# A change to a kernel

A Trainium2 kernel in Tile. Each change is traced through the code before it is run; then its result is given, and at the end why.

## The inputs

From the reference program:

~~~python
D_MODEL = 1024
BATCH = 1
SEQ = 2048
DEPTH = 1
MIX_WIDTH = D_MODEL
ATTN_WIDTH = MIX_WIDTH // 2
LRU_WIDTH = MIX_WIDTH - ATTN_WIDTH
HEAD_DIM = 64
N_ATTN_HEADS = ATTN_WIDTH // HEAD_DIM
LRU_BLOCK = 64
N_LRU_BLOCKS = LRU_WIDTH // LRU_BLOCK
CONV_WIDTH = 4
LRU_C = 8.0
ROPE_THETA = 500000.0
ROPE_DIMS = HEAD_DIM // 4
DILATED_PATTERNS = ((128, 1), (512, 4), (2048, 16))
D_FF = 4 * D_MODEL
IN_COLS = 3 * ATTN_WIDTH + 2 * LRU_WIDTH
EPS = 1e-6
NEG = -1e30
kernel_name = "hybrid_rglru_dilated_attn_adaln_block"
_drawn_inputs = setup_inputs
def setup_inputs(seed: int = 0) -> dict:
    key = jax.random.key(seed)
    ks = jax.random.split(key, 24)
    f32 = jnp.float32
    def nrm(k, shape, scale):
        return jax.random.normal(k, shape, f32) * scale
    x = nrm(ks[0], (BATCH, SEQ, D_MODEL), 1.0)
    c = nrm(ks[1], (BATCH, D_MODEL), 1.0)
    offsets = jax.random.randint(ks[2], (BATCH, 1), 0, 1024, dtype=jnp.int32)
    positions = (offsets + jnp.arange(SEQ, dtype=jnp.int32)[None, :]).astype(jnp.int32)
    w_ada = nrm(ks[3], (DEPTH, D_MODEL, 6 * D_MODEL), 0.5 * D_MODEL ** -0.5)
    b_ada = nrm(ks[4], (DEPTH, 6 * D_MODEL), 0.02)
    norm1_g = 1.0 + nrm(ks[5], (DEPTH, D_MODEL), 0.02)
    w_in = nrm(ks[6], (DEPTH, D_MODEL, IN_COLS), D_MODEL ** -0.5)
    conv_w = nrm(ks[7], (DEPTH, CONV_WIDTH, LRU_WIDTH), CONV_WIDTH ** -0.5)
    conv_b = nrm(ks[8], (DEPTH, LRU_WIDTH), 0.02)
    lru_wa = nrm(ks[9], (DEPTH, 2, N_LRU_BLOCKS, LRU_BLOCK, LRU_BLOCK), LRU_BLOCK ** -0.5)
    lru_ba = nrm(ks[10], (DEPTH, 2, LRU_WIDTH), 0.02)
    lru_wx = nrm(ks[11], (DEPTH, 2, N_LRU_BLOCKS, LRU_BLOCK, LRU_BLOCK), LRU_BLOCK ** -0.5)
    lru_bx = nrm(ks[12], (DEPTH, 2, LRU_WIDTH), 0.02)
    u = jax.random.uniform(ks[13], (DEPTH, 2, LRU_WIDTH), f32, 0.9, 0.999)
    a0 = u ** (1.0 / LRU_C)
    lru_lam = jnp.log(a0) - jnp.log1p(-a0)
    attn_out_g = 1.0 + nrm(ks[14], (DEPTH, ATTN_WIDTH), 0.02)
    lru_out_g = 1.0 + nrm(ks[15], (DEPTH, LRU_WIDTH), 0.02)
    w_out = nrm(ks[16], (DEPTH, MIX_WIDTH, D_MODEL), MIX_WIDTH ** -0.5)
    norm2_g = 1.0 + nrm(ks[17], (DEPTH, D_MODEL), 0.02)
    w_ff1 = nrm(ks[18], (DEPTH, D_MODEL, D_FF), D_MODEL ** -0.5)
    w_ff2 = nrm(ks[19], (DEPTH, D_FF, D_MODEL), D_FF ** -0.5)
    final_g = 1.0 + nrm(ks[20], (D_MODEL,), 0.02)
    return {"x": x, "c": c, "positions": positions, "w_ada": w_ada, "b_ada": b_ada,
            "norm1_g": norm1_g, "w_in": w_in, "conv_w": conv_w, "conv_b": conv_b,
            "lru_wa": lru_wa, "lru_ba": lru_ba, "lru_wx": lru_wx, "lru_bx": lru_bx,
            "lru_lam": lru_lam, "attn_out_g": attn_out_g, "lru_out_g": lru_out_g,
            "w_out": w_out, "norm2_g": norm2_g, "w_ff1": w_ff1, "w_ff2": w_ff2,
            "final_g": final_g}
def setup_inputs(seed=0):
    import zlib
    import numpy as np
    out = dict(_drawn_inputs(seed))
    spreads = {}
    factors = {'norm1_g': 8.0,
     'conv_b': 4.441,
     'lru_ba': 45.1,
     'lru_bx': 39.175,
     'attn_out_g': 122.305,
     'lru_out_g': 122.836,
     'norm2_g': 18.597,
     'final_g': 27.966}
    for name, (base, spread) in spreads.items():
        noise = np.random.default_rng([zlib.crc32(name.encode()), seed]).standard_normal(out[name].shape)
        drawn = base * np.exp(spread * noise) if base else spread * noise
        out[name] = __import__('jax').numpy.asarray(drawn.astype(out[name].dtype))
    for name, factor in factors.items():
        out[name] = (out[name] * factor).astype(out[name].dtype)
    return out
~~~

## The kernel

This version passes the check below. Parts that the changes do not touch are left out, as marked.

~~~python
from contextlib import ExitStack, contextmanager
import numpy as np
import concourse.bass as bass
import concourse.tile as tile
from concourse import mybir
from concourse._compat import with_exitstack
F32 = mybir.dt.float32
F32R = mybir.dt.float32r
BF16 = mybir.dt.bfloat16
I32 = mybir.dt.int32
AF = mybir.ActivationFunctionType
ALU = mybir.AluOpType
AX = mybir.AxisListType
P = 128
S = 2048
D = 1024
NT = S // P
NH = 8
HD = 64
DFF = 4096
# ... lines 21 to 44 left out
def block_kernel(ctx: ExitStack, tc, x, vecs, pos, w_ada, b_ada, fg, w_in, lwa, lwx, w_out, w1, w2, cst, out):
    nc = tc.nc
    V, G, A, T, SY = nc.vector, nc.gpsimd, nc.scalar, nc.tensor, nc.sync
    cp = ctx.enter_context(tc.tile_pool(name="cp", bufs=1))
    sx = ctx.enter_context(tc.tile_pool(name="sx", bufs=1))
    stage = ExitStack()
    sb = [stage.enter_context(tc.tile_pool(name="sb", bufs=1))]
    ps = ctx.enter_context(tc.tile_pool(name="ps", bufs=1, space=bass.MemoryType.PSUM))
    dr = ctx.enter_context(tc.tile_pool(name="dr", bufs=1, space=bass.MemoryType.DRAM))
    BUFS = {"hT": 8, "L8": 6, "wh": 4, "r4": 4, "st": 6, "t2": 8, "bc": 2}
    PBUFS = {"mm": 3, "tr": 2, "g": 3}
    cnt = [0]
    def sbt(tag, shape, dt=F32):
        cnt[0] += 1
        return (sx if tag in ("L8", "st") else sb[0]).tile(list(shape), dt, tag=tag, name=f"{tag}_{cnt[0]}", bufs=BUFS[tag])
    def pst(tag, shape=(P, 512), dt=F32):
        cnt[0] += 1
        return ps.tile(list(shape), dt, tag=tag, name=f"p{tag}_{cnt[0]}", bufs=PBUFS[tag])
    def drt(name, shape, dt=F32):
        return dr.tile(list(shape), dt, tag=name, name=name)
    def cpt(name, shape, dt=F32):
        return cp.tile(list(shape), dt, tag=name, name=name)
    def f(ap):
        return ap.bitcast(F32)
    def mm(o, l, r, st, sp):
        T.matmul(o, l, r, start=st, stop=sp, skip_group_check=True)
    def rnd(eng, o, i):
        if eng is A:
            A.activation(o, i, AF.Copy)
        elif eng is V:
            V.tensor_copy(o, i)
        else:
            G.tensor_scalar(o, i, 1.0, None, ALU.mult)
    ck = cpt("ck", (P, C_KEEP))
    SY.dma_start(ck, cst[:, 0:C_KEEP])
    vr = sbt("t2", (P, P))
    G.memset(vr, 0.0)
    SY.dma_start(vr[0:V_ROWS], vecs)
    ident = ck[:, C_ID:C_ID + P]
    perm = ck[:, C_PM:C_PM + P]
    identb = cpt("identb", (P, P), BF16)
    mb1 = cpt("mb1", (P, 256), BF16)
    mb2 = cpt("mb2", (P, 256), BF16)
    ones = cpt("ones", (P, P))
    V.memset(ones, 1.0)
    junk = cpt("junk", (P, 1024), BF16)
    pc = pst("tr")
    T.transpose(pc[:, 0:P], vr, ident)
    vc = cpt("vc", (P, P))
    V.tensor_copy(vc, pc[:, 0:P])
    sc = cpt("sc", (P, 8))
    A.activation(sc, vc[:, V_C:V_C + 8], AF.Tanh, scale=0.5)
    V.scalar_tensor_tensor(sc, sc, 1.0, vc[:, V_C:V_C + 8], ALU.add, ALU.mult)
    V.tensor_scalar(sc, sc, 0.5, None, ALU.mult)
    Dbc = [drt(f"Dbc{i}", (P, D)) for i in range(2)]
    Dxr = [drt(f"Dxr{j}", (P, S + 8)) for j in range(4)]
    Dh = [[drt(f"Dh{g}_{i}", (P, S)) for i in range(4)] for g in range(2)]
    Dcs = drt("Dcs", (P, 2, 2, 512))
    Dq = [[drt(f"D{n}{i}", (NH, HD, S)) for i in range(2)] for n in "qk"]
    Dv = drt("Dv", (NH, S, HD))
    Dg = [drt(f"Dg{j}", (P, S)) for j in range(4)]
    Drec = [drt(f"Drec{i}", (4, P, S)) for i in range(2)]
    Dat = [drt(f"Dat{i}", (4, P, S)) for i in range(2)]
# ... lines 108 to 114 stand in the diff
    onr = sbt("L8", (2, S))
    G.memset(onr, 1.0)
    hooks = []
    def later(fn, k=1):
        hooks.append([k, fn])
    def tick():
        for h in hooks:
            h[0] -= 1
        due = [h for h in hooks if h[0] <= 0]
        hooks[:] = [h for h in hooks if h[0] > 0]
        for _, fn in due:
            fn()
    side = []
    def step(n=1):
        tick()
        for _ in range(n):
            side[:] = [g for g in side if run(g, 1)]
    def flush():
        while hooks or side:
            step()
    def run(g, n=10 ** 9):
        for _ in range(n):
            if next(g, "end") == "end":
                return False
        return True
    def ada(v, tag):
        acc = sbt(tag, (P, D))
        nxt = None
        for k in range(5):
            t, nxt = nxt, None
            if k < 4:
                nxt = sbt("L8", (P, 2, D))
                SY.dma_start(nxt, w_ada[256 * k:256 * (k + 1), v * D:(v + 1) * D].rearrange("(k p) c -> p k c", p=P))
            if t is not None:
# ... lines 149 to 157 left out
    def ada_cols(v, acc, dst, g_col=None):
        pc = pst("tr")
# ... lines 160 to 164 left out
        if g_col is not None:
            V.scalar_tensor_tensor(dst, dst, 1.0, vc[:, g_col:g_col + 8], ALU.add, ALU.mult)
    def ada_rows(v, acc, i):
        br = sbt("t2", (1, 512)), sbt("t2", (1, 512))
        for hf in range(2):
            SY.dma_start(br[hf], b_ada[v:v + 1, hf * 512:(hf + 1) * 512])
        for hf in range(2):
            s = slice(hf * 512, (hf + 1) * 512)
            p_ = pst("g")
            T.matmul(p_, ones, acc[:, s], start=True, stop=False, skip_group_check=True)
            T.matmul(p_, ones[0:1, :], br[hf], start=False, stop=True, skip_group_check=True)
            t = sbt("st", (P, 512))
            A.activation(t, p_, AF.Copy)
            SY.dma_start(Dbc[i][:, s], t)
    gs1, sh1, gs2, sh2 = (cpt(n, (P, 8)) for n in ("gs1", "sh1", "gs2", "sh2"))
    def more_ada():
        for v, fin in ((4, lambda a: ada_cols(4, a, gs2, V_N2)), (3, lambda a: ada_cols(3, a, sh2)),
                       (2, lambda a: ada_rows(2, a, 0)), (5, lambda a: ada_rows(5, a, 1))):
            acc = None
            for acc in ada(v, "bc"):
# ... lines 185 to 187 left out
        SY.dma_start(dst, bass.AP(tensor=src.tensor, offset=src.offset, ap=[[0, P], [1, n]]))
    def wraw(src):
        raw = sbt("r4", (P, D))
        SY.dma_start(raw, src)
        return raw
    def wsplit(raw, hi_eng, lo_eng, col=None, row=None, tag="wh", row_eng=G):
        if row is not None and col is not None:
            V.scalar_tensor_tensor(raw, raw, col, row, ALU.mult, ALU.mult)
        elif row is not None:
            row_eng.tensor_tensor(raw, raw, row, ALU.mult)
        w = sbt(tag, (P, 2, D), F32R)
        rnd(hi_eng, w[:, 0, :], raw)
        for c in range(2) if lo_eng is G else ():
            cs = slice(512 * c, 512 * (c + 1))
            G.tensor_tensor(w[:, 1, cs], raw[:, cs], f(w[:, 0, cs]), ALU.subtract)
        if lo_eng is V:
            V.tensor_tensor(w[:, 1, :], raw, f(w[:, 0, :]), ALU.subtract)
        return w
    QC, KCOL, VC, XR, GR = (list(range(4 * i, 4 * i + 4)) for i in range(5))
    wjobs = XR + GR + XR + GR + 2 * (QC + KCOL + VC)
    wraws, wready = [], []
    def rawfill(n):
        for _ in range(n):
            if wjobs:
                c = wjobs.pop(0)
                wraws.append((c, wraw(w_in[c])))
    def wfill(n):
        for _ in range(n):
            if not wraws:
                rawfill(1)
            if wraws:
                c, raw = wraws.pop(0)
                w = wsplit(raw, V, G)
                wready.append(w.rearrange("p s (k c) -> p s k c", k=2 if c in VC else 8))
# ... lines 222 to 229 left out
    G.memset(mhalf, -0.5)
    def rstd_g(get, n, out_=None, apart=False):
        rs_n[0] += 1
        v_, y, z = (cp.tile([P, 1], F32, tag=f"r{t}", name=f"r{t}{rs_n[0]}", bufs=8) for t in "vyz")
        V.tensor_scalar(v_, get, 1.0 / n, EPS, ALU.mult, ALU.add)
        yield y
        G.tensor_tensor(y, v_, mhalf[:, 0:1], ALU.pow)
# ... lines 237 to 248 left out
    def tr_bank(ts, k, tag="tr"):
        p_ = pst(tag)
# ... lines 251 to 260 left out
    def tr_evac(hT, k, p_, gs, sh):
        hi = hT[k // 4][:, k % 4, :]
# ... lines 263 to 281 left out
        A.activation(junk, t, AF.Square, accum_out=ss)
        rs = rstd_from(ss, D)
        V.tensor_scalar(t, t, rs[:, 0:1], None, ALU.mult)
    def proj(pt, w, hT):
        n = 0
        for k in range(8):
            hi, lo = hT[k // 4][:, k % 4, :], hT[2 + k // 4][:, k % 4, :]
# ... lines 289 to 311 left out
        A.activation(s1, s1, AF.Tanh, scale=0.7978845608028654 * 0.044715)
# ... lines 313 to 315 left out
    def evac_qk(n):
        def evac(u, g, pt):
            cs = slice(512 * g, 512 * (g + 1))
            scale = 0.125 if n == 0 else 1.0
# ... lines 320 to 348 left out
    for _ in range(3):
# ... lines 350 to 381 left out
    bld = build(xs, hTs[3], gs1, sh1)
# ... lines 383 to 389 left out
    for cols, evac in ((XR, evac_xr), (GR, evac_gr)):
        for e in units(cols, (2, 3), evac):
# ... lines 392 to 406 left out
            if n == 14:
                h0 = hTs[2]
                hTs[0] = new_hT()
                bld = build(xs, hTs[0], gs1, sh1)
# ... lines 411 to 447 left out
    bld = build(xs, hTs[1], gs1, sh1)
# ... lines 449 to 485 left out
    def lru_load(j):
# ... lines 487 to 491 left out
        raw = sbt("t2", (P, 2, 2, 64))
# ... lines 493 to 497 left out
    def lru(j, ld, nxt):
        xr, raw, wg = ld
        for b in range(2):
            s = slice(64 * b, 64 * b + 64)
            r4 = raw[s].rearrange("p d k o -> p (d k) o")
# ... lines 503 to 505 left out
        hi = sbt("L8", (P, S), F32R)
        lo = sbt("L8", (P, S), F32R)
# ... lines 508 to 522 left out
        for i in range(4):
            work = []
            for d, n in ((0, i), (1, 3 - i)):
# ... lines 526 to 528 left out
                for kd in range(2):
                    pg = pst("g")
                    wi = 2 * d + kd
                    mm(pg, wg[:, 0, wi], hi[:, cs], True, False)
                    mm(pg, wg[:, 0, wi], lo[:, cs], False, False)
                    mm(pg, wg[:, 1, wi], hi[:, cs], False, True)
                    t = sbt("t2", (P, 512))
                    A.activation(t, pg, AF.Tanh, scale=0.5, bias=hb[:, 8 * kd + 4 * d + j:8 * kd + 4 * d + j + 1])
                    th.append(t)
                tr, ti = th
                a = sbt("t2", (P, 512))
                A.activation(a, tr, AF.Exp, scale=k_, bias=k_)
                q = sbt("t2", (P, 512))
                k2_ = lk2[:, 4 * d + j:4 * d + j + 1]
                A.activation(q, tr, AF.Exp, scale=k2_, bias=k2_)
                A.activation(tr, tr, AF.Tanh, scale=k_, bias=k_)
                work.append((d, cs, a, tr, ti, q))
                yield 3.2
            for d, cs, a, tr, ti, q in work:
                V.scalar_tensor_tensor(tr, q, 1.0, tr, ALU.add, ALU.mult)
                V.scalar_tensor_tensor(ti, ti, 1.0, xc[:, cs], ALU.add, ALU.mult)
            yield 2.4
            for d, cs, a, tr, ti, q in work:
                A.activation(tr, tr, AF.Sqrt, scale=-1.0)
            yield 3.2
            for d, cs, a, tr, ti, q in work:
                V.scalar_tensor_tensor(ti, ti, 0.5, tr, ALU.mult, ALU.mult)
# ... lines 556 to 562 left out
            if i >= 2:
                for d, cs, a, tr, ti, q in work:
                    G.tensor_tensor(H[:, cs], H[:, cs], q, ALU.add)
            yield 2.4
        g_ = sbt("L8", (P, S), F32R)
        SY.dma_start(f(g_), Dg[j])
        yield 2.5
        for n in range(4):
# ... lines 571 to 573 left out
            G.tensor_tensor(H[:, cs].bitcast(F32R), H[:, cs], f(g_[:, cs]), ALU.subtract)
# ... lines 575 to 579 left out
    def all_lru():
        nxt = [lru_load(0)]
        for j in range(4):
            yield from lru(j, nxt.pop(0), nxt)
    def v_half(ws, g, i, s, pt):
        hT = hTs[g]
        if pt is None:
            pt = pst("mm")
        ts = slice(i * P, (i + 1) * P)
        for k in range(4 * s, 4 * s + 4):
            w = ws[k // 2]
            hi, lo = hT[k // 4][:, k % 4, ts], hT[2 + k // 4][:, k % 4, ts]
            for n, (l, r) in enumerate(((hi, w[:, 0, k % 2]), (hi, w[:, 1, k % 2]), (lo, w[:, 0, k % 2]))):
                mm(pt, l, r, k == 0 and n == 0, k == 7 and n == 2)
        if s == 0:
            return pt
        vt = sbt("st", (P, NH, HD))
        A.activation(vt, pt.rearrange("p (h d) -> p h d", h=NH), AF.Copy)
# ... lines 598 to 616 left out
        hTs[g] = new_hT()
        for i in range(4):
            SY.dma_start(f(hTs[g][i]).rearrange("p k t -> p (k t)"), Dh[g - 2][i])
    def wout_units(r0, gcol, tag):
        row = sbt("bc", (P, D))
        SY.dma_start(row, Dbc[0])
        ws = []
        for k in range(4):
            raw = wraw(w_out[r0 + k * P:r0 + (k + 1) * P, :])
            ws.append(wsplit(raw, V, G, col=vc[:, gcol + k:gcol + k + 1], row=row, tag=tag))
            yield ws
    def wout_load(t, Dsrc, st_=None, apart=False):
        if st_ is None:
            st_ = sbt("r4", (P, 2, 4, P), F32R)
        ts = slice(t * P, (t + 1) * P)
        for j0, j1 in ((0, 3), (3, 4)) if apart else ((0, 4),):
            for i in range(2):
                SY.dma_start(f(st_[:, i, j0:j1]), Dsrc[i][j0:j1, :, ts].rearrange("j p t -> p j t"))
        return st_[:, 0], st_[:, 1]
    def wout_tile(st_, ws, evac):
        bk = []
        for hf in range(2):
            pt = pst("mm")
            cs = slice(512 * hf, 512 * (hf + 1))
            n = 0
            for k in range(4):
                for l, r in ((st_[0][:, k], ws[k][:, 0, cs]), (st_[0][:, k], ws[k][:, 1, cs]),
                             (st_[1][:, k], ws[k][:, 0, cs])):
                    mm(pt, l, r, n == 0, n == 11)
                    n += 1
            bk.append((hf, cs, pt))
        for b in bk:
# ... lines 649 to 655 stand in the diff
        sm = sbt("st", (P, 4, P))
        V.tensor_tensor(sm, f(o[1][0]), f(o[1][1]), ALU.add)
        yield
        A.activation(sm, sm, AF.Square)
        yield
        V.tensor_tensor(sm[:, 0:2], sm[:, 0:2], sm[:, 2:4], ALU.add)
        V.tensor_tensor(sm[:, 0], sm[:, 0], sm[:, 1], ALU.add)
        yield
        pq = pst("g")
        T.matmul(pq[:, 0:1], sm[:, 0], ones[:, 0:1], start=True, stop=True)
        for o[2] in rstd_g(pq[:, 0:1], 512):
            yield
        o[3] = True
    def out_l(t):
        o = lx.pop(t)
        xt = o[0]
        def evac(hf, cs, pt):
            while not o[3]:
                step()
            V.scalar_tensor_tensor(xt[:, cs], pt, o[2][:, 0:1], xt[:, cs], ALU.mult, ALU.add)
        wout_tile(o[1], wl, evac)
        later(lambda: SY.dma_start(Dxl[t], xt), 1)
    mk = sbt("st", (P, 512))
    SY.dma_start(mk, cst[:, C_MK:C_MK + 512])
    V.tensor_copy(identb, ident)
    V.tensor_copy(mb1, mk[:, 0:256])
    V.tensor_copy(mb2, mk[:, 256:512])
    mw1 = mb1.unsqueeze(1).to_broadcast((P, 2, 256))
    mw2 = mb2.unsqueeze(1).to_broadcast((P, 2, 256))
    mw3 = mb1[:, 64:192].unsqueeze(1).to_broadcast((P, 4, 128))
    class Head:
        pass
    def load_head(h, tag="hT"):
        H = Head()
        H.h, H.v = h, [None] * 3
        H.QA, H.QB, H.KA, H.KB = (sbt(tag, (P, S), F32R) for _ in range(4))
# ... lines 692 to 695 left out
        G.memset(f(H.QB)[64:66], 0.0)
        H.mc = cp.tile([P, 48], F32, tag="mc", name=f"mc{h}", bufs=2)
        return H
    def load_v(H, tag="L8", parts=(0, 1, 2)):
        h = H.h
        for i in parts:
            v = H.v[i] = sbt(tag, (P, 16, 66))
            G.memset(v[:, :, 64:65], 1.0)
            G.memset(v[:, :, 65:66], 0.0)
# ... lines 705 to 710 left out
    def clip(lo, n, step=1):
        a, b = max(lo, 0), min(lo + 256, n)
        return a, b, a - lo
    def maxpass(H):
        QA, QB, KA, KB, mc = H.QA, H.QB, H.KA, H.KB, H.mc
        def bank(p_, blocks):
            for e, (q0, qs, k0, ks, nk, off, idx) in enumerate(blocks):
                qsl = slice(q0, q0 + qs * 127 + 1, qs)
                ksl = slice(k0, k0 + ks * (nk - 1) + 1, ks)
                mm(p_[:, e, 0:nk], QA[:, qsl], KA[:, ksl], True, False)
                mm(p_[:, e, 0:nk], QB[0:66, qsl], KB[0:66, ksl], False, True)
            for e, (q0, qs, k0, ks, nk, off, idx) in enumerate(blocks):
                V.tensor_tensor_reduce(junk[:, 0:nk], p_[:, e, 0:nk], mb1[:, off:off + nk], 1.0, -3e38, ALU.add,
                                       ALU.max, mc[:, idx:idx + 1])
        for i in range(8):
            bl = []
            for qt in (2 * i, 2 * i + 1):
                a, b, off = clip(128 * qt - 64, S)
                bl.append((128 * qt, 1, a, 1, b - a, off, qt))
            bank(pst("tr", (P, 2, 256)), bl)
            yield
        for c in range(4):
            for mh in range(2):
                bl = []
                for m in (2 * mh, 2 * mh + 1):
                    a, b, off = clip(128 * m - 64, 512)
                    bl.append((512 * m + c, 4, 4 * a + c, 4, b - a, off, 16 + 4 * c + m))
                bank(pst("tr", (P, 2, 256)), bl)
                yield
        for c in range(4):
            bank(pst("tr", (P, 4, 128)), [(r, 16, r, 16, 128, 64, 32 + r) for r in range(c, 16, 4)])
            yield
    def mrows(H):
        mc = H.mc
        R2 = sbt("st", (P, 4, 32, 4))
# ... lines 746 to 748 left out
        R3 = sbt("st", (P, 8, 16))
# ... lines 750 to 752 left out
        p_ = pst("tr", (P, 4, 128))
        T.transpose(p_[0:16, 0], mc[:, 0:16], ident)
        for m in range(4):
            T.matmul(p_[0:16, 1], ck[:, C_S2 + 16 * m:C_S2 + 16 * m + 16],
                     R2[:, m].rearrange("p a c -> p (a c)"), start=(m == 0), stop=(m == 3), skip_group_check=True)
        T.matmul(p_[0:16, 2], ck[:, C_S3:C_S3 + 16], R3.rearrange("p a r -> p (a r)"), start=True, stop=True,
                 skip_group_check=True)
        yield
        M = cp.tile([16, 128], F32, tag="M", name=f"M{H.h}", bufs=1)
        V.tensor_reduce(M, p_[0:16, 0:3].rearrange("p x t -> p t x"), AX.X, ALU.max)
        mh = cp.tile([16, 128], F32R, tag="mh", name=f"mh{H.h}", bufs=1)
        ml = cp.tile([16, 128], F32R, tag="ml", name=f"ml{H.h}", bufs=1)
        yield
        A.activation(mh, M, AF.Copy, scale=-1.0)
        yield
        V.scalar_tensor_tensor(ml, M, -1.0, f(mh), ALU.mult, ALU.subtract)
        yield
        for i, s in enumerate((mh, ml)):
            SY.dma_start(f(H.QB)[64 + i:65 + i, :].rearrange("o (r t) -> o r t", t=128), f(s))
    def softmax_bank(pS):
        pf = sbt("t2", (P, 512))
        A.activation(pf, pS, AF.Exp)
        return pf
    def pv_mm(o, v, p_, first):
        mm(o[0:66], v, p_, first, True)
    def attend(H):
# ... lines 779 to 787 left out
        bank = {}
        def pv1(i, pf):
            for e in range(2):
                kt = 2 * i + e
                a, b, off = clip(128 * kt - 64, S)
                for g in range(4):
                    lo, hi = max(a, 512 * g), min(b, 512 * (g + 1))
# ... lines 795 to 817 left out
        def pv2(cm, pf):
# ... lines 819 to 821 left out
            for e in range(2):
                m = 2 * mh + e
                lo, hi = max(32 * m - 16, 0), min(32 * m + 48, 128)
# ... lines 825 to 834 left out
        for c in range(4):
            for mh in range(2):
# ... lines 837 to 839 left out
                for e in range(2):
                    m = 2 * mh + e
                    lo, hi = max(32 * m - 16, 0), min(32 * m + 48, 128)
# ... lines 843 to 864 left out
    def finish_head(H):
# ... lines 866 to 869 left out
        for _ in range(3):
# ... lines 871 to 873 left out
        for _ in range(2):
            yield
        Lb = []
        for hf in range(2):
            Lb.append(sbt("bc", (64, D)))
            src = Drl[h][:, hf * D:(hf + 1) * D]
            SY.dma_start(Lb[hf], bass.AP(tensor=src.tensor, offset=src.offset, ap=[[0, 64], [1, D]]))
        for _ in range(3):
            yield
        hi = [None] * 4
        eng = V if h == NH - 1 else G
        for n in range(7):
            for i, what in ((n, 0), (n - 1, 1), (n - 2, 2), (n - 3, 3)):
# ... lines 887 to 890 left out
                if what == 0:
                    eng.tensor_tensor(acc[0:64, cs], acc[0:64, cs], Lb[q // 2][:, q % 2 * 512:(q % 2 + 1) * 512],
                                      ALU.mult)
                elif what == 1:
                    hi[q] = sbt("st", (64, 512), F32R)
                    A.activation(hi[q], acc[0:64, cs], AF.Copy)
                elif what == 2:
                    eng.tensor_tensor(acc[0:64, cs].bitcast(F32R), acc[0:64, cs], f(hi[q]), ALU.subtract)
                else:
                    SY.dma_start(Dat[0][u, 64 * e:64 * e + 64, cs], f(hi[q]))
# ... lines 901 to 905 left out
    def rest():
# ... lines 907 to 909 left out
        for n in v_groups(0, 1):
            if n == 2:
                cs23 = sbt("L8", (P, 2, 2, 512))
# ... lines 913 to 927 left out
        for n in v_groups(2, 3):
            if n == 0:
                heads[0] = load_head(0, "L8")
                mx = maxpass(heads[0])
            if n >= 1:
                run(mx, 5)
            if n == 4:
                run(mx)
                side.append(mrows(heads[0]))
            if n >= 0:
                step(2)
# ... lines 939 to 950 left out
    run(lr_)
    flush()
# ... lines 953 to 957 left out
    load_v(hd, "hT", (0,))
    tl = 0
    for h in range(NH):
        nxt = load_head(h + 1) if h + 1 < NH else None
        if h == 0:
            load_v(hd, "hT", (1, 2))
        for _ in range(plan[h]):
# ... lines 965 to 967 left out
        more = list(range(tl, min(tl + plan[h + 1], tl + 2)))
        at, mx = attend(hd), maxpass(nxt) if nxt is not None else iter(())
        wu = wout_units(512, V_LG, "wh") if h == 0 else wout_units(0, V_AG, "hT") if nxt is None else iter(())
        n, going = 0, nxt is not None
        while run(at, 1):
            if going and not run(mx, 2 if n % MX == MX - 1 else 1):
                going = False
                side.append(mrows(nxt))
            step()
            n += 1
            if nxt is not None and n in ((9, 10) if h == 0 else LN) and more:
                t = more.pop(0)
                load_l(t)
                later(lambda t=t: side.append(sumsq(lx[t])), LD)
            if n % 2 == 1:
                wu_ = next(wu, None)
                if h == 0:
                    wl = wu_ or wl
                elif nxt is None:
                    wa = wu_ or wa
            if nxt is None and n in (11, 12):
                load_l(more[n - 11])
                later(lambda n=n: side.append(sumsq(lx[more[n - 11]])), 5)
        if going:
            run(mx)
            side.append(mrows(nxt))
        flush()
        if nxt is not None:
            load_v(nxt)
        fin = finish_head(hd)
        next(fin)
        side.append(fin)
# ... lines 1000 to 1006 stand in the diff
        side.append(sumsq(lx[t]))
    out_l(tl + 1)
    flush()
    out_l(tl + 2)
    out_l(tl + 3)
    flush()
    order = list(range(8, 16)) + list(range(8))
    la_, xn = {}, {}
    def load_a(t):
        if t % 2 == 0:
            la_["pair"] = sbt("L8", (P, 2, D))
        xt = la_["pair"][:, t % 2]
        st_ = wout_load(t, Dat, apart=t in order[:3])
        SY.dma_start(xt, Dxl[t])
        la_[t] = [xt, st_, None, False]
    def norm2(t, xt):
        ss = cp.tile([P, 1], F32, tag="ss1", name=f"ss1_{t}", bufs=4)
        A.activation(junk, xt, AF.Square, accum_out=ss)
        yield
        later(lambda: SY.dma_start(Dx1[t], xt), 1)
        for r2 in rstd_g(ss, D):
            yield
        if t % 2 == 0:
            xn["pair"] = sbt("L8", (P, 2, D))
        xn[t] = xn["pair"][:, t % 2]
        V.tensor_scalar(xn[t], xt, r2[:, 0:1], None, ALU.mult)
    def out_a(t):
        o = la_.pop(t)
        xt = o[0]
        def evac(hf, cs, pt):
            while not o[3]:
                step()
            V.scalar_tensor_tensor(xt[:, cs], pt, o[2][:, 0:1], xt[:, cs], ALU.mult, ALU.add)
            if hf == 0:
# ... lines 1041 to 1053 stand in the diff
            for t_ in order[:3]:
                load_a(t_)
            for t_ in order[:2]:
                side.append(sumsq(la_[t_]))
        if i + 2 < NT:
            side.append(sumsq(la_[order[i + 2]]))
        out_a(t)
        if i % 4 == 1 and i > 4:
# ... lines 1062 to 1223 stand in the diff
            for l, r in ((w[:, 0, ks], hi[:, k]), (w[:, 0, ks], lo[:, k]), (w[:, 1, ks], hi[:, k])):
                mm(pt, l, r, n == 0, n == 11)
                n += 1
        after = [g for g in after if run(g, 1)]
        if prev is not None:
            g = evac1(*prev)
# ... lines 1230 to 1240 stand in the diff
    steps2 = [(m, p) for m in ORD2 for p in range(NP)]
    N2 = len(steps2)
    C = {}
    gate2, fgb = sbt("row", (P, D)), sbt("row", (P, D))
    raws2, wts2, hraw, hids = {}, {}, {}, {}
    TILES = {i: [8 + 4 * (i - 1) + e for e in range(4)] + [4 * (i - 1) + e for e in range(4)] for i in (1, 2)}
    def ld2(s):
        m, p = steps2[s]
        x_, sg, y_ = RIGHT[m]
        t = sbt("w2", (P, 2, 512))
        for i, blk in enumerate((x_, y_) if sg else (x_,)):
            r0, j = (p + NP * (blk // 10 - 1)) * P, blk % 10 - 1
            SY.dma_start(t[:, i], w2[r0:r0 + P, 512 * j:512 * (j + 1)])
        raws2[s] = (t[:, 0], t[:, 1])
        hraw[s] = sbt("xr", (P, 2, 512))
        SY.dma_start(hraw[s], Dhx[m][p])
    def prep2(s):
        m, p = steps2[s]
        x_, y_ = raws2.pop(s)
        if RIGHT[m][1]:
            t = sbt("st", (P, 512))
            signed(V, t, x_, RIGHT[m][1], y_)
            if m == 6:
                V.tensor_tensor(t, t, gate2[:, 512:], ALU.mult)
        else:
            t = x_
        w = sbt("wf", (P, 2, 512), F32R)
        halves(t, w[:, 0], w[:, 1], V)
        wts2[s] = w
        r_ = hraw.pop(s)
        h = sbt("L8", (P, 2, 2, 512), F32R)
        A.activation(h[:, 0], r_, AF.Copy)
        for e in range(2):
            G.tensor_tensor(h[:, 1, e], r_[:, e], f(h[:, 0, e]), ALU.subtract)
        hids[s] = h.rearrange("p s a t -> p s (a t)")
    def evac2(m, i, pt):
        t1, t2 = TILES[1][i], TILES[2][i]
        d1, d2 = slice(0, 512), slice(512, D)
        if m == 4:
            C[t1], C[t2] = sbt("C", (P, D)), sbt("C", (P, D))
            A.activation(C[t1][:, d1], pt, AF.Copy)
            V.tensor_copy(C[t2][:, d1], pt)
        elif m == 2:
            V.tensor_tensor(C[t2][:, d1], pt, C[t2][:, d1], ALU.add)
            A.activation(C[t2][:, d2], pt, AF.Copy, scale=-1.0)
        elif m == 7:
            V.tensor_tensor(C[t1][:, d1], pt, C[t1][:, d1], ALU.add)
        elif m == 3:
            A.activation(C[t1][:, d2], pt, AF.Copy)
            V.tensor_tensor(C[t2][:, d2], pt, C[t2][:, d2], ALU.add)
        elif m == 5:
            V.tensor_tensor(C[t1][:, d2], pt, C[t1][:, d2], ALU.add)
            V.tensor_tensor(C[t1][:, d1], C[t1][:, d1], pt, ALU.subtract)
        elif m == 1:
            V.tensor_tensor(C[t1][:, d1], pt, C[t1][:, d1], ALU.add)
            V.tensor_tensor(C[t2][:, d2], pt, C[t2][:, d2], ALU.add)
        else:
            V.tensor_tensor(C[t2][:, d2], pt, C[t2][:, d2], ALU.add)
            side.append(final(t2))
    def resid(t, eng):
        xt = sbt("xt", (P, D))
        SY.dma_start(xt, Dx1[t])
        yield
        for hf in range(2):
            cs = slice(512 * hf, 512 * (hf + 1))
            eng.tensor_tensor(C[t][:, cs], C[t][:, cs], gate2[:, cs], ALU.mult)
        yield
        for hf in range(2):
            cs = slice(512 * hf, 512 * (hf + 1))
            eng.tensor_tensor(C[t][:, cs], C[t][:, cs], xt[:, cs], ALU.add)
    def final(t):
        xt = C[t]
        cnt[0] += 1
        ss = cp.tile([P, 1], F32, tag="ss1", name=f"ssf_{cnt[0]}", bufs=4)
        A.activation(junk, xt, AF.Square, accum_out=ss)
        yield
        for r in rstd_g(ss, D):
            yield
        V.scalar_tensor_tensor(xt, xt, r[:, 0:1], fgb, ALU.mult, ALU.mult)
        SY.dma_start(out[t * P:(t + 1) * P, :], xt)
# ... lines 1321 to 1331 left out
    bcast_row(fgb, fg, D)
# ... lines 1333 to 1335 left out
    for s, (m, p) in enumerate(steps2):
# ... lines 1337 to 1340 left out
        w, h = wts2.pop(s), hids.pop(s)
        if p == 0:
            pts = [pst(("mm", "g", "tr")[i % 3]) for i in range(8)]
        for i in range(8):
            ts = slice(i * P, (i + 1) * P)
            mm(pts[i], h[:, 0, ts], w[:, 0], p == 0, False)
            mm(pts[i], h[:, 0, ts], w[:, 1], False, False)
            mm(pts[i], h[:, 1, ts], w[:, 0], False, p == NP - 1)
            if p == NP - 1:
                evac2(m, i, pts[i])
                if m == 6:
                    step(2)
        if m == ORD2[-1]:
            if p == 0:
                fin = finals()
            if p >= 1:
                run(fin, 6)
    run(fin)
    flush()
_SHAPES = [("x", (S, D)), ("vecs", (V_ROWS, P)), ("pos", (1, S)), ("w_ada", (D, 6 * D)), ("b_ada", (6, D)),
           ("fg", (1, D)), ("w_in", (20, P, D)), ("lwa", (2, 8, 64, 64)),
           ("lwx", (2, 8, 64, 64)), ("w_out", (D, D)), ("w1", (DFF // P, P, D)), ("w2", (DFF, D)), ("cst", (P, C_COLS))]
# ... lines 1363 to 1380 left out
def kernel(**inputs):
# ... lines 1382 to 1384 left out
    data = lay_out(inputs)
    arrays, args = {}, []
    for name, shape in _SHAPES:
        arrays[f"in_{name}"] = data[name]
        args.append(nc.dram_tensor(f"in_{name}", shape, mybir.dt.from_np(data[name].dtype), kind="ExternalInput").ap())
# ... lines 1390 to 1394 left out
~~~

## The check

Each version is built for the chip and then run in the instruction-level simulator with its race detector on. The run must end, and the outputs must be finite and agree with the reference within bounds. A version can fail by a data race, a semaphore race, a deadlock, NaN or inf, wrong values, a read of memory that it has not written, or a refusal by the build. The simulator fills memory that was never written with NaN and refuses most reads of bytes that still belong to an earlier tile. Tile gives a tile its slot at its first write; tiles of one tag take their slots in the order in which the code first writes them, while other ready work may be reordered; a deadlock over slots is found when the kernel is built.

## Change 1, to the kernel above

~~~diff
--- before.py
+++ after.py
@@ -108,7 +108,7 @@
     Dxl = [drt(f"Dxl{t}", (P, D)) for t in range(NT)]
     Dx1 = [drt(f"Dx1{t}", (P, D)) for t in range(NT)]
     Dh2 = [{(k, j): drt(f"Dh2{a}{k}{j}", (P, 4, 512)) for k in (1, 2) for j in (1, 2)} for a in range(2)]
-    Dhh = [{i: drt(f"Dhh{a}{i}", (16, P, 512)) for i in (12, 21)} for a in range(2)]
+    Dhc = {m: drt(f"Dhc{m}", (P, 4, 512)) for m in (1, 3, 4, 6, 7)}
     Dhx = {m: drt(f"Dhx{m}", (16, P, 2, 512)) for m in range(1, 8)}
     Drl = [drt(f"Drl{h}", (1, S)) for h in range(NH)]
     Done = drt("Done", (2, S))
@@ -649,7 +649,12 @@
             evac(*b)
     lx = {}
     def load_l(t, tag="r4"):
-        xt, st_ = sbt(tag, (P, D)), sbt(tag, (P, 2, 4, P), F32R)
+        if tag == "L8":
+            if t % 2 == 0:
+                lx["pair"] = sbt(tag, (P, 2, D)), sbt(tag, (P, 2, 2, 4, P), F32R)
+            xt, st_ = (e[:, t % 2] for e in lx["pair"])
+        else:
+            xt, st_ = sbt(tag, (P, D)), sbt(tag, (P, 2, 4, P), F32R)
         SY.dma_start(xt, x[t * P:(t + 1) * P, :])
         lx[t] = [xt, wout_load(t, Drec, st_), None, False]
     def sumsq(o):
@@ -1000,7 +1005,7 @@
         hd = nxt
     run(wu)
     for t in (tl + 2, tl + 3):
-        load_l(t, "hT")
+        load_l(t, "L8")
     out_l(tl)
     step(6)
     for t in (tl + 2, tl + 3):
@@ -1041,13 +1046,149 @@
                 step(2)
         wout_tile(o[1], wa, evac)
         side.append(norm2(t, xt))
+    LEFT = {1: (11, 1, 22), 2: (21, 1, 22), 3: (11, 0, 0), 4: (22, 0, 0), 5: (11, 1, 12), 6: (21, -1, 11), 7: (12, -1, 22)}
+    RIGHT = {1: (11, 1, 22), 2: (11, 0, 0), 3: (12, -1, 22), 4: (21, -1, 11), 5: (22, 0, 0), 6: (11, 1, 12), 7: (21, 1, 22)}
+    NP = DFF // P // 2
+    bks = {}
+    def signed(eng, o, a, sign, b):
+        eng.tensor_tensor(o, a, b, ALU.add if sign > 0 else ALU.subtract)
+    def halves(raw, hi, lo, lo_eng):
+        A.activation(hi, raw, AF.Copy)
+        lo_eng.tensor_tensor(lo, raw, f(hi), ALU.subtract)
+    def operand(m, tag):
+        bks[m] = sbt(tag, (P, 4, 512), F32R), sbt(tag, (P, 4, 512), F32R)
     def build2(a, j, ts):
-        for k in range(8):
+        one, two = (2, 4) if j == 1 else (5, 3)
+        keep = {}
+        if a == 0:
+            for m in (one, two):
+                operand(m, "hT" if j == 1 else "wh")
+        for k in range(8) if j == 1 else (4, 5, 6, 7, 0, 1, 2, 3):
             p_ = tr_bank(ts, k)
+            t = sbt("st" if a else "t2", (P, 512))
+            A.activation(t, p_, AF.Identity, scale=gs2[:, k:k + 1], bias=sh2[:, k:k + 1])
+            yield
+            SY.dma_start(Dh2[a][k // 4 + 1, j][:, k % 4], t)
+            if a == 0:
+                q = k % 4
+                if q not in keep:
+                    keep[q] = t
+                    halves(t, bks[one][0][:, q], bks[one][1][:, q], V)
+                else:
+                    u = keep[q]
+                    G.tensor_tensor(u, t, u, ALU.subtract)
+                    halves(u, bks[two][0][:, q], bks[two][1][:, q], V)
+    OA, OB = (2, 4, 5, 3), (1, 6, 7)
+    steps1 = [(0, m, p) for o in (OA, OB) for p in (0, 1) for m in o]
+    steps1 += [(a, m, p) for a in range(2) for p in range(0 if a else 2, NP) for m in OA + OB]
+    N1 = len(steps1)
+    raws1, wslot, xslot = {}, [], []
+    xn_ = [0]
+    def w1_load(p, u):
+        t = sbt("r4", (P, D))
+        SY.dma_start(t, w1[p + NP * u])
+        raws1[p, u + 1] = t
+    def w1_prep(s):
+        _, m, p = steps1[s]
+        x_, sg, y_ = LEFT[m]
+        x_, y_ = (raws1[p, b // 10][:, 512 * (b % 10 - 1):512 * (b % 10)] if b else None for b in (x_, y_))
+        t = x_
+        if sg:
             t = sbt("st", (P, 512))
-            A.activation(t, p_, AF.Identity, scale=gs2[:, k:k + 1], bias=sh2[:, k:k + 1])
-            yield
-            SY.dma_start(Dh2[a][k // 4 + 1, j][:, k % 4], t)
+            signed(G, t, x_, sg, y_)
+        w = wslot[(s + 4) % 6]
+        halves(t, w[:, 0], w[:, 1], V)
+    def new_slots():
+        t = sbt("L8", (P, 2, 2, 512), F32R)
+        return [t[:, 0], t[:, 1]]
+    def b_prep(a, m):
+        x_, sg, y_ = RIGHT[m]
+        hi, lo = bks[m]
+        for k in range(4):
+            t = sbt("st", (P, 512))
+            if a and sg:
+                SY.dma_start(t, Dhc[m][:, k])
+            else:
+                SY.dma_start(t, Dh2[a][x_ // 10, x_ % 10][:, k])
+                if sg:
+                    t2 = sbt("st", (P, 512))
+                    SY.dma_start(t2, Dh2[a][y_ // 10, y_ % 10][:, k])
+            yield
+            if sg and not a:
+                signed(G, t, t, sg, t2)
+            halves(t, hi[:, k], lo[:, k], G if a and k == 3 else V)
+            yield
+    def sums2():
+        for m in Dhc:
+            x_, sg, y_ = RIGHT[m]
+            for k in range(4):
+                t, t2 = sbt("st", (P, 512)), sbt("st", (P, 512))
+                SY.dma_start(t, Dh2[1][x_ // 10, x_ % 10][:, k])
+                SY.dma_start(t2, Dh2[1][y_ // 10, y_ % 10][:, k])
+                yield
+                signed(G, t, t, sg, t2)
+                yield
+                SY.dma_start(Dhc[m][:, k], t)
+                yield
+    blk = {}
+    def sq_relu(t):
+        A.activation(t, t, AF.Relu)
+        A.activation(t, t, AF.Square)
+    def put(a, m, p, t):
+        SY.dma_start(Dhx[m][p][:, a], t)
+    def new_x():
+        xn_[0] += 1
+        return xslot[xn_[0] % len(xslot)]
+    def evac1(s, pt):
+        a, m, p = steps1[s]
+        if m == 2:
+            blk[p, 21], blk[p, 22] = sbt("t2", (P, 512)), sbt("t2", (P, 512))
+            A.activation(blk[p, 21], pt, AF.Copy)
+            A.activation(blk[p, 22], pt, AF.Copy, scale=-1.0)
+        elif m == 4:
+            h = blk[p, 11] = sbt("t2", (P, 512))
+            A.activation(h, pt, AF.Copy)
+            V.tensor_tensor(blk[p, 21], pt, blk[p, 21], ALU.add)
+            yield
+            sq_relu(blk[p, 21])
+        elif m == 5:
+            h = blk[p, 12] = sbt("t2", (P, 512))
+            A.activation(h, pt, AF.Copy)
+            V.tensor_tensor(blk[p, 11], blk[p, 11], pt, ALU.subtract)
+        elif m == 3:
+            V.tensor_tensor(blk[p, 12], pt, blk[p, 12], ALU.add)
+            V.tensor_tensor(blk[p, 22], pt, blk[p, 22], ALU.add)
+            yield
+            sq_relu(blk[p, 12])
+        elif m == 1:
+            V.tensor_tensor(blk[p, 22], pt, blk[p, 22], ALU.add)
+            V.tensor_tensor(blk[p, 11], pt, blk[p, 11], ALU.add)
+        elif m == 6:
+            h = blk[p, 22]
+            V.tensor_tensor(h, pt, h, ALU.add)
+            sq_relu(h)
+            yield
+            x2, x7 = new_x(), new_x()
+            V.tensor_tensor(x7, blk[p, 21], h, ALU.subtract)
+            G.tensor_tensor(x2, blk[p, 12], h, ALU.add)
+            yield
+            put(a, 4, p, h)
+            put(a, 7, p, x7)
+            put(a, 2, p, x2)
+        else:
+            h, h22, x5, x6 = (blk.pop((p, i)) for i in (11, 22, 21, 12))
+            V.tensor_tensor(h, pt, h, ALU.add)
+            sq_relu(h)
+            yield
+            x1_ = new_x()
+            V.tensor_tensor(x5, x5, h, ALU.add)
+            G.tensor_tensor(x6, x6, h, ALU.subtract)
+            G.tensor_tensor(x1_, h, h22, ALU.add)
+            yield
+            put(a, 3, p, h)
+            put(a, 5, p, x5)
+            put(a, 6, p, x6)
+            put(a, 1, p, x1_)
     bld = []
     for i, t in enumerate(order):
         if i == 0:
@@ -1062,162 +1203,46 @@
             t0 = order[i - 5]
             bld.append(build2((i - 5) // 8, (i - 5) // 4 % 2 + 1, [xn[e] for e in range(t0, t0 + 4)]))
         step(2)
-        bld = [b for b in bld if run(b, 3)]
+        bld = [b for b in bld if run(b, 4)]
         if i + 3 < NT:
             load_a(order[i + 3])
-    flush()
+        if i == 13:
+            w1_load(0, 1)
+            wslot += new_slots()
+        if i == 14:
+            w1_load(0, 0)
     for b in bld:
         run(b)
-    run(build2(1, 2, [xn[e] for e in range(4, 8)]))
-    LEFT = {1: (11, 1, 22), 2: (21, 1, 22), 3: (11, 0, 0), 4: (22, 0, 0), 5: (11, 1, 12), 6: (21, -1, 11), 7: (12, -1, 22)}
-    RIGHT = {1: (11, 1, 22), 2: (11, 0, 0), 3: (12, -1, 22), 4: (21, -1, 11), 5: (22, 0, 0), 6: (11, 1, 12), 7: (21, 1, 22)}
-    stage.close()
-    NP = DFF // P // 2
-    BUFS.update({"c21": NP, "c11": NP, "c22": NP, "wr": 4, "wf": 3, "hx": 7})
-    st1 = ExitStack()
-    sb[0] = st1.enter_context(tc.tile_pool(name="f1", bufs=1, reuse_waits="tile"))
-    banks = [0]
-    def bank():
-        banks[0] += 1
-        return pst(("mm", "g", "tr", "mm", "g", "tr", "mm", "g")[banks[0] % 8])
-    def signed(eng, o, a, sign, b):
-        eng.tensor_tensor(o, a, b, ALU.add if sign > 0 else ALU.subtract)
-    def halves(raw, hi, lo, lo_eng):
-        A.activation(hi, raw, AF.Copy)
-        lo_eng.tensor_tensor(lo, raw, f(hi), ALU.subtract)
-    ORD1 = (2, 4, 5, 3, 1, 6, 7)
-    steps1 = [(a, m, p) for a in range(2) for m in ORD1 for p in range(NP)]
-    raws1, wts1, bks = {}, {}, {}
-    def w1_load(s):
-        _, m, p = steps1[s]
-        x_, sg, y_ = LEFT[m]
-        t = sbt("wr", (P, 2, 512))
-        if sg and x_ // 10 == y_ // 10:
-            u = p + NP * (x_ // 10 - 1)
-            SY.dma_start(t.rearrange("p a c -> p (a c)"), w1[u])
-            raws1[s] = (t[:, x_ % 10 - 1], t[:, y_ % 10 - 1])
-            return
-        for i, blk in enumerate((x_, y_) if sg else (x_,)):
-            k = blk % 10 - 1
-            SY.dma_start(t[:, i], w1[p + NP * (blk // 10 - 1)][:, 512 * k:512 * (k + 1)])
-        raws1[s] = (t[:, 0], t[:, 1])
-    def w1_prep(s):
-        _, m, p = steps1[s]
-        x_, y_ = raws1.pop(s)
-        if LEFT[m][1]:
-            t = sbt("st", (P, 512))
-            signed(V, t, x_, LEFT[m][1], y_)
-        else:
-            t = x_
-        w = sbt("wf", (P, 2, 512), F32R)
-        halves(t, w[:, 0], w[:, 1], V if m == 7 else G)
-        wts1[s] = w
-    def b_prep(a, m):
-        hi, lo = sbt("L8", (P, 4, 512), F32R), sbt("L8", (P, 4, 512), F32R)
-        bks[a, m] = (hi, lo)
-        x_, sg, y_ = RIGHT[m]
-        for k in range(4):
-            t = sbt("st", (P, 512))
-            SY.dma_start(t, Dh2[a][x_ // 10, x_ % 10][:, k])
-            if sg:
-                t2 = sbt("st", (P, 512))
-                SY.dma_start(t2, Dh2[a][y_ // 10, y_ % 10][:, k])
-            yield
-            if sg:
-                signed(V, t, t, sg, t2)
-            halves(t, hi[:, k], lo[:, k], V)
-            yield
-    c = {}
-    hx = {}
-    def sq_relu_v(t):
-        V.scalar_tensor_tensor(t, t, 0.0, t, ALU.max, ALU.mult)
-    def sq_relu_a(t):
-        A.activation(t, t, AF.Relu)
-        A.activation(t, t, AF.Square)
-    def new_c(kind, p):
-        c[kind, p] = sbt("c21" if kind == 12 else f"c{kind}", (P, 512))
-        return c[kind, p]
-    def hx_load(s):
-        a, m, p = steps1[s]
-        if m in (6, 7):
-            for i in (12, 21):
-                hx[s, i] = sbt("hx", (P, 512))
-                SY.dma_start(hx[s, i], Dhh[a][i][p])
-    def put(a, m, p, t):
-        SY.dma_start(Dhx[m][p][:, a], t)
-    def evac1(s, pt):
-        a, m, p = steps1[s]
-        if m == 2:
-            A.activation(new_c(21, p), pt, AF.Copy)
-            A.activation(new_c(22, p), pt, AF.Copy, scale=-1.0)
-        elif m == 4:
-            A.activation(new_c(11, p), pt, AF.Copy)
-            h = c.pop((21, p))
-            V.tensor_tensor(h, pt, h, ALU.add)
-            yield
-            sq_relu_v(h)
-            yield
-            SY.dma_start(Dhh[a][21][p], h)
-        elif m == 5:
-            A.activation(new_c(12, p), pt, AF.Copy)
-            V.tensor_tensor(c[11, p], c[11, p], pt, ALU.subtract)
-        elif m == 3:
-            h = c.pop((12, p))
-            V.tensor_tensor(h, pt, h, ALU.add)
-            V.tensor_tensor(c[22, p], pt, c[22, p], ALU.add)
-            yield
-            sq_relu_v(h)
-            yield
-            SY.dma_start(Dhh[a][12][p], h)
-        elif m == 1:
-            V.tensor_tensor(c[11, p], pt, c[11, p], ALU.add)
-            V.tensor_tensor(c[22, p], pt, c[22, p], ALU.add)
-        elif m == 6:
-            h = c[22, p]
-            V.tensor_tensor(h, pt, h, ALU.add)
-            sq_relu_a(h)
-            yield
-            x2, x7 = hx.pop((s, 12)), hx.pop((s, 21))
-            V.tensor_tensor(x2, x2, h, ALU.add)
-            V.tensor_tensor(x7, x7, h, ALU.subtract)
-            yield
-            put(a, 4, p, h)
-            put(a, 2, p, x2)
-            put(a, 7, p, x7)
-        else:
-            h, h22 = c.pop((11, p)), c.pop((22, p))
-            V.tensor_tensor(h, pt, h, ALU.add)
-            sq_relu_a(h)
-            yield
-            x1_, x5, x6 = sbt("st", (P, 512)), hx.pop((s, 21)), hx.pop((s, 12))
-            V.tensor_tensor(x5, x5, h, ALU.add)
-            G.tensor_tensor(x1_, h, h22, ALU.add)
-            G.tensor_tensor(x6, x6, h, ALU.subtract)
-            yield
-            put(a, 3, p, h)
-            put(a, 5, p, x5)
-            put(a, 1, p, x1_)
-            put(a, 6, p, x6)
-    N1 = len(steps1)
-    LW, LP = 4, 2
-    for s in range(LW):
-        w1_load(s)
-    run(b_prep(0, ORD1[0]))
+    PB = ("mm", "g", "tr", "mm", "g", "tr", "mm", "g")
+    LP = 3
+    wslot += new_slots() + new_slots()
+    for m in (1, 6):
+        operand(m, "hT")
+    xslot += [t[:, 512 * e:512 * (e + 1)] for t in (sbt("bc", (P, D)), sbt("bc", (P, D))) for e in range(2)]
     for s in range(LP):
         w1_prep(s)
-    after, bp, prev = [], iter(()), None
+    w1_load(1, 1)
+    w1_load(1, 0)
+    loads = [(p, u) for p in list(range(2, NP)) + list(range(NP)) for u in (1, 0)]
+    after, prev = [], None
+    bp = [b_prep(0, 1)]
+    sm = sums2()
     for s, (a, m, p) in enumerate(steps1):
-        if p == 2:
-            nxt = steps1[s + NP - 2][:2] if s + NP - 2 < N1 else None
-            bp = b_prep(*nxt) if nxt is not None else iter(())
-        if s + LW < N1:
-            w1_load(s + LW)
-        if s + 2 < N1:
-            hx_load(s + 2)
+        if s == 6:
+            flush()
+            run(build2(1, 2, [xn[e] for e in range(4, 8)]))
+            operand(7, "L8")
+            t = sbt("L8", (P, 4, 512))
+            xslot += [t[:, e] for e in range(4)]
+            bp += [b_prep(0, 6), b_prep(0, 7)]
         if s + LP < N1:
             w1_prep(s + LP)
-        w, (hi, lo) = wts1.pop(s), bks[a, m]
-        pt = bank()
+            if steps1[s + LP][1] == 7:
+                for _ in range(2):
+                    if loads:
+                        w1_load(*loads.pop(0))
+        w, (hi, lo) = wslot[(s + 4) % 6], bks[m]
+        pt = pst(PB[s % 8])
         n = 0
         for k in range(4):
             ks = slice(k * P, (k + 1) * P)
@@ -1230,11 +1255,19 @@
             if run(g, 1):
                 after.append(g)
         prev = (s, pt)
-        run(bp, 1)
+        if s < 6:
+            step(2)
+        if a == 0 and p == NP - 1:
+            bp.append(b_prep(1, m))
+        for _ in range(3 if s < 14 or bp and len(bp) > 1 else 2):
+            if bp and not run(bp[0], 1):
+                bp.pop(0)
+        if s > 20 and a == 0 and p < NP - 1:
+            run(sm, 1)
     after.append(evac1(*prev))
     while after:
         after = [g for g in after if run(g, 1)]
-    st1.close()
+    stage.close()
     BUFS.update({"C": NT, "xr": 4, "w2": 4, "wf": 4, "xt": 2, "row": 2})
     sb[0] = ctx.enter_context(tc.tile_pool(name="f2", bufs=1, reuse_waits="tile"))
     ORD2 = (4, 2, 7, 3, 5, 1, 6)
~~~

### Trace

1. Hunks, in order.
- H1: DRAM `Dhh` is replaced by `Dhc[m]`, (P,4,512), m in 1,3,4,6,7.
- H2, H3: `load_l` for tl+2, tl+3 uses paired "L8" tiles instead of four "hT" tiles.
- H4: `build2` fills `bks` in "hT"/"wh" for a=0 and takes t from "t2". `steps1` is reordered. `w1_load` uses "r4". Adds `wslot`, `xslot`, `sums2`. `evac1` keeps `blk` in "t2".
- H5: `run(b, 4)`, early `w1_load`, `new_slots`. The `flush()`, `stage.close()` and pool f1 are removed. The main loop is rewritten, and the last `build2` moves to s==6.
- H6: `step(2)`, the `bp` queue, `run(sm, 1)`, `stage.close()` at the end.

2. H2/H3. `out_l(tl)` to `out_l(tl + 3)` end the 16 tiles, so tl=12. t=14 is even and creates `lx["pair"]`, and t=15 takes index 1. Each tile holds 2048 fp32, as an "L8" tile of (P,S) does. Both halves are DMA-written before `sumsq`.

3. `build2` timing. It has 8 yields, and each k finishes after its yield. Started at i=5: `run(b, 4)` at i=5 and 6 gives 8 nexts, and i=7 completes k=7. The builds are (0,1) at i=5, (0,2) at i=9 and (1,1) at i=13, ending at i=15. For j=1, k=0..3 give block 11 to m=2 (`2: (11, 0, 0)`), then `t - u` = 21−11 to m=4. For j=2 the order 4..7 gives 22 to m=5, then 12−22 to m=3. Both agree with RIGHT. The in-place `G.tensor_tensor(u, t, u, ...)` follows the DMA read of u, and Tile orders that WAR.

4. "hT", 8 slots. `wa` holds 4 until `out_a` at i=15. Operands 2 and 4 take the other 4, which H3 freed from `load_l`. Operands 1 and 6 are first written in `b_prep`, after the last `out_a`, so they take `wa`'s slots. "wh", 4 slots: `wl` is last read in `out_l(tl + 3)`, before operands 5 and 3 are written from i=9 on.

5. "r4", 4 slots, around i=13/14. At the end of i=12, st(13), st(14) and st(15) are live. `w1_load(0, 1)` comes after `out_a` at i=13, and `w1_load(0, 0)` after i=14. Then (1,1) and (1,0) follow i=15. That makes four raws live and no fifth.
The first m==7 prep is step 10 = (0,7,0), traced at s=7. The loads (2,1) and (2,0) come right after the last readers of the p=0 raws, since step 9 was prepped at s=6. Step 13, prepped at s=10, frees p=1 for p=3.
Steady state: the m=7 prep of p loads p+2. `loads` has 14+16 pairs, so a=0 p=14,15 load a=1's p=0,1. The keys `raws1[0, ·]` were last read at s=7, and `raws1[p, ·]` is overwritten only after p's last prep. Each overwrite lands on the intended weights.

6. `wslot`. The prep of s+3 writes slot (s+7)%6 while step s reads (s+4)%6. The slot being written was last read at step s−3, already traced.

7. "L8", 6 slots. xn pairs: A=(8,9), B, C, D, E=(0,1), F, G=(4,5), H=(6,7). The `la_` pairs are P0..P7.
At i=13, `build2(1,1)` holds E and F, G is live, and P6 and P7 are live, which makes 5. The i=13 slot tile is `wslot[0:2]`, first written by `w1_prep(2)`, index 6%6=0. `w1_prep(0)` writes index 4, the third tile. All of these come after the loop.
E and F are released after the build's last transposes, at i=14. P7 stays live until `norm2(7)` runs. H is written by `norm2(6)` or later through `step(2)`.
Before s=6 the set is at most G, H, P7 and three slot tiles, which is 6. The tile with indices 2,3 is first written by prep(4) at s=1, and P6 is long dead by then. By s=6 `norm2(7)` has released P7, and `build2(1,2)` then releases G and H. Operand 7 hi, operand 7 lo and the xslot tile bring the count to 6 with the slot tiles.

8. "t2", 8 slots. Steps 0..7 run OA for p=0 and p=1, allocating 21, 22, 11 and 12 for each: 8 tiles. p=2's first write is `evac1(14)`, traced at s=15. p=0's tiles are last read in `evac1(10)`, which starts at s=11 and puts at s=13, so they are traced earlier. In steady state at most two p are live. The a=0 `keep` tiles number 4 plus 1.

9. Are operands 1, 6 and 7 written before their matmuls? `b_prep` has 8 yields, k is written at next 2k+2, and the 9th next pops it. With 3 nexts per step while s<14, `b_prep(0, 1)` is written by s=2 and popped there. From s=6: m=6 gets nexts 1–3 at s=6, 4–6 at s=7, and 7–9 at s=8, before its first use at step 9. m=7 runs at s=9, 10 and 11.
Step 10 is (0,7,0), from `for p in (0, 1) for m in o` with OB: steps 8, 9, 10 = m 1, 6, 7. When step 10's matmuls are traced, only three nexts of `b_prep(0, 7)` have run, at the end of s=9. Next 1 loads k=0, next 2 runs `halves` for k=0, and next 3 loads k=1.
The matmuls read `hi[:, k]` and `lo[:, k]` for k=0..3. k=1 is written at the end of s=10, and k=2, 3 at s=10–11, all later in program order.

10. Check of the count at s=6..8. The `bp +=` comes at the top of s=6, and `bp` has been empty since s=2. The loop count `3 if s < 14` gives nexts 1–3 at s=6, 4–6 at s=7, and at s=8 next 7, next 8 (k=3 written) and next 9 returning "end", which pops. No iteration is left for m=7 at s=8. Step 9 stands: the matmuls of step 10 read k=1..3 of `bks[7]` before any write under those tile names. The later `halves` writes are ordered after those reads as WAR. The slots are "L8" slots last held by P7, G or H, so the bytes still belong to an earlier tile, and the simulator refuses that read.

11. The a=1 refill, briefly. At p=15, `b_prep(1, m)` is appended after m's last a=0 matmul, one per step from s=105. At 3 nexts per step, each takes 3 steps, so generator j is written by s=107+3j. Its first use is at s=112+j. For j=3 (m=3) that is written at 116 and used at 115, so stale a=0 data is partly read, and more so for m=1, 6 and 7. This gives wrong values, later than step 10.

12. `sums2` needs 60 nexts, and s=21..104 gives 84, so `Dhc` is complete before use. `build2(1,2)` wrote its source at s=6. The new GpSimd operands are all SBUF. Removing pool f1 lowers space.

13. Ranking. The slot counts for "hT", "r4", "L8" and "t2" close without a cycle, although they are tight, so a build deadlock is possible but not shown. The read of `bks[7]` k=1..3 at step 10 is certain on every schedule and comes before the stale-value fault at a=1. The forecast is a refused read of bytes not yet written under that tile.

Verdict before the run: it reads memory that it has not written, or goes out of bounds (chance of passing: 4 in 100).

### Result

The version read memory that it had not written, or went out of bounds.

~~~text
RuntimeError: Attempt to read data for sbuf tensor L8_1676_10877 (id: 1228) accessed memory that's potentially conflicting with
  - L8_1589_10359 (line 59, id: 1151)
~~~

## Trying a fix

Steps 9 and 10 found it: L8_1676 is likely an operand 7 tile, read at step 10 before `b_prep(0, 7)` fills k=1..3; L8_1589 held those bytes. Five nexts each step also cure step 11's late a=1 refills.

~~~diff
--- before.py
+++ after.py
@@ -1260,5 +1260,5 @@
         if a == 0 and p == NP - 1:
             bp.append(b_prep(1, m))
-        for _ in range(3 if s < 14 or bp and len(bp) > 1 else 2):
+        for _ in range(5):
             if bp and not run(bp[0], 1):
                 bp.pop(0)
~~~

From s=6, 20 nexts precede step 10, and operand 7 needs 17. For a=1, 35+5j nexts precede step 112+j, against 9j+8 needed; the tightest is j=6, 65 against 62. No tile is added, and each `b_prep` still follows its operand's last a=0 matmul. Denser "st" use keeps its order, with at most two tiles pending in `b_prep`. A hidden value or ordering fault in the later, never reached steps is the main risk. Chance of passing: 79 in 100.

The patched version passed the check.

The pass confirms that the queue's pace was the fault: at five nexts a step, operand 7 is filled before step 10 and each a=1 refill before its first use. The patch cures both and gives up nothing of the change, though the late refills had no failing run of their own. The slack at m=7 is three nexts. The patched version was not run on a chip.

## Why change 1 failed

The rule comes from the code and the message: a read traced before the write of those bytes sees the slot's earlier content, and a refill traced after a read leaves that read the old operand. The earlier kernel ran its first `b_prep` whole before the loop and each later one from `p == 2`, at one next per step, so its eight yields fitted into the 14 steps left before the operand's first matmul.

By the code, a chip would multiply stale SBUF bytes into block 11 of p=0 and give wrong output (not run).

The trace in hindsight. Steps 9 and 10 decided it, by the right cause, and their counts hold. Step 11 is false in part: "At 3 nexts per step" fails at s=105, where `len(bp) > 1` is false and two run, and "written by s=107+3j" gives 125 for j=6 where the count is 126, since s=124 to 126 run two each. Its finding for m=3, written at 116 and used at 115, stands by the code, but the failing run stopped before it. Step 10's "P7, G or H" is not confirmed by the message. Step 12's "lowers space" was never summed. The runs settle step 13's doubt: the build found no slot deadlock and space sufficed, and the patched version passed with the same tiles.

To carry over. When generators that fill matmul operands share one queue with a fixed number of nexts per step, count the nexts, including the one that pops each earlier generator, up to each operand's first matmul. Do it for the last generator queued and again for each refill.
